# A change to a kernel

A Trainium2 kernel in raw Bass. Each change is traced through the code before it is run; then its result is given, and at the end why.

## The inputs

From the reference program:

~~~python
D_MODEL = 1024
BATCH = 1
SEQ = 512
DEPTH = 2
GRID_W = 64
CTX_LEN = 256
CHUNK = 128
A_GROUPS = 4
A_W = D_MODEL // 2
A_GROUP_DIM = A_W // A_GROUPS
B_HEAD_DIM = 64
B_W = D_MODEL // 2
B_HEADS = B_W // B_HEAD_DIM
WIN_H = 8
WIN_W = 16
MIX_IN = 2 * A_W + 3 * B_W
MIX_OUT = A_W + B_W
CONV_K = 31
CONV_W = D_MODEL
FFN = 4 * D_MODEL
N_EVEN = (DEPTH + 1) // 2
N_ODD = DEPTH // 2
EPS = 1e-6
NEG = -1e30
CHUNK_2 = 64
Q_BLOCK = 128
N_A_LAYERS = DEPTH // 2
N_B_LAYERS = DEPTH - N_A_LAYERS
HEAD_DIM = 64
FOX_HEADS = D_MODEL // HEAD_DIM
DIFF_HEADS = D_MODEL // (2 * HEAD_DIM)
DIFF_V_DIM = 2 * HEAD_DIM
D_FF = 2816
CONV_WIDTH = 3
ROPE_THETA = 10000.0
LN_EPS = 1e-5
RMS_EPS = 1e-5
DN_ALPHA = (2 * DEPTH) ** 0.25
DN_BETA = (8 * DEPTH) ** -0.25
_drawn_inputs = setup_inputs
def setup_inputs(seed=0):
    out = dict(first_inputs(seed))
    for name, value in second_inputs(seed + 1).items():
        if name != "x":
            out[name + "_2"] = value
    return out
def setup_inputs(seed=0):
    import zlib
    import numpy as np
    out = dict(_drawn_inputs(seed))
    spreads = {}
    factors = {'ctx': 83.264,
     'ln_v_g': 23.121,
     'b_sp': 10.768,
     'rpb': 64.0,
     'b_pw1': 8.0,
     'b_dw': 7.974,
     'ln_c_g': 5.343,
     'ln_c_b': 8.0,
     'b_pw2': 8.0,
     'b_lambda_2': 3.184,
     'b_subln_g_2': 83.556,
     'ffn_conv_b_2': 6.414,
     'c_ctx': 8.0}
    for name, (base, spread) in spreads.items():
        noise = np.random.default_rng([zlib.crc32(name.encode()), seed]).standard_normal(out[name].shape)
        drawn = base * np.exp(spread * noise) if base else spread * noise
        out[name] = __import__('jax').numpy.asarray(drawn.astype(out[name].dtype))
    for name, factor in factors.items():
        out[name] = (out[name] * factor).astype(out[name].dtype)
    return out
~~~

## The kernel

This version passes the check below. Parts that the changes do not touch are left out, as marked.

~~~python
import concourse.bass as bass
from concourse import mybir
from contextlib import ExitStack
F32 = mybir.dt.float32
F32R = mybir.dt.float32r
ALU = mybir.AluOpType
ACT = mybir.ActivationFunctionType
AX = mybir.AxisListType
ALPHA = (2 * 2) ** 0.25
NPLACE = 8
NRAW = 5
NEGV = -1e30
EPS = (1e-6, 1e-5)
# ... lines 14 to 19 left out
VC = {}
_at = 0
for _n, _w in VEC_LAYOUT:
    VC[_n] = _at
    _at += _w
NVEC = _at
# ... lines 26 to 30 left out
    def inc(self, *key, by=1):
        self.n += by
        self.at[key] = self.n
        return self.h, by
    def also(self, *key):
        self.at[key] = self.n
    def of(self, *key):
        return self.h, self.at[key] if Signal.sure else self.at.get(key, 0)
    def past(self, *key):
        return self.h, self.at.get(key, 0)
    def now(self):
        return self.h, self.n
# ... lines 43 to 45 left out
    def wait_ge(self, h, v):
        if self.had.get(id(h), 0) < v:
            self.e.wait_ge(h, v)
            self.had[id(h)] = v
class Counting:
    def then_inc(self, h, by):
        return self
    def wait_ge(self, h, v):
        return self
    def matmul(self, *a, **k):
        return self
# ... lines 57 to 59 left out
def program(nc, I, out):
    ctx = ExitStack()
    with ctx:
# ... lines 63 to 78 left out
        X = sb("X", [128, 8, 512])
        HHI = sb("HHI", [128, 8, 512], F32R)
        hofs = base[0]
        HLO = sb("HLO", [128, 8, 512], F32R)
# ... lines 83 to 98 left out
        ST = at("ST", [128, 3, 4, 540], F32, gofs + 6528)
        QV = at("QV", [128, 4, 1024], F32, qofs)
        ACC = sb("ACC", [128, 2048])
        VEC = sb("VEC", [128, NVEC])
# ... lines 103 to 105 left out
        MOD = sb("MOD", [128, 96])
        MODC = sb("MODC", [128, 16])
        AB = sb("AB", [128, 64])
        SM = sb("SM", [128, 64])
        CM = sb("CM", [128, 128])
        NRM = sb("NRM", [128, 48])
# ... lines 112 to 115 left out
        T = [at(f"T{i}", [128, 512], F32, sofs + 2048 * i)[:, :] for i in range(14)]
        S1, S2 = [at(f"S{i + 1}", [128, 512], F32, sofs + 2048 * (14 + i)) for i in range(2)]
        PS = [ctx.enter_context(nc.psum_tensor(f"PS{i}", [128, 512], F32)) for i in range(8)]
        def V(name, i=0, p=128):
            return VEC[0:p, VC[name] + i:VC[name] + i + 1]
        chunks, weights = [], []
        mods_behind = {}
        stage = {}
# ... lines 124 to 223 left out
        l_st = [signal(f"l_st{s}") for s in range(3)]
        l_sw = [signal(f"l_sw{s}") for s in range(2)]
        l_out = [signal(f"l_out{s}") for s in range(3)]
        gemm, stat, spread, mvec, msum, score, trans, pv, conv, row = [
            signal("p_" + n) for n in ("gemm", "stat", "spread", "mvec", "msum", "score", "trans", "pv", "conv", "row")]
        whi, aev, square, affine, ex, put, half_a, small_a, diag = [
            signal("a_" + n) for n in ("whi", "ev", "square", "affine", "exp", "put", "hi", "small", "diag")]
        wlo, dev, total, norm, centred, hlo, ff, mod, mcol, ab, soft, tile, tap, small_d = [
            signal("d_" + n) for n in ("wlo", "ev", "total", "norm", "centred", "hlo", "ff", "mod", "mcol", "ab", "soft", "tile",
                                       "tap", "small")]
        one, bias, pad, masked, taps = [signal("g_" + n) for n in ("one", "bias", "pad", "masked", "taps")]
        HALF = (slice(0, 256), slice(256, 512))
        GB = (0, 1, 2, 5, 6)
        where = {}
# ... lines 238 to 247 left out
        VF = [t[:, :] for t in T[0:4]]
# ... lines 249 to 265 left out
        BIAS_AT = [[] for _ in range(17)]
        for _n in range(8, 24):
            _p, _v, _o = BIAS[_n - 8]
            BIAS_AT[4 * _p + (0, 2, 3)[_v]].append(_n)
        CO, WD = Q1, VC["w_dw"]
# ... lines 271 to 276 stand in the diff
        PTB = at_t("PTB", [128, 4, 512], 7 * 2048)
        PTBS = [PTB, ACC[:, :].rearrange("p (j q) -> p j q", j=4)]
        SB = SM[:, 24:56]
        FOX_UNITS = []
# ... lines 281 to 292 left out
        ZC = [T[3], T[4], T[5], T[12], T[13]]
        GI = [(gi, mm) for gi, (g0, cnt) in enumerate(GRP) for mm in range(cnt)]
        RC, RS = T[12], T[13]
        LC = [[T[0], T[1]], [T[2], T[3]]]
        LD = [T[4], T[5]]
# ... lines 298 to 329 left out
        def ready_all(sig, *key):
            return lambda k, half: [(sig, key + (k,))]
        def ready_half(tr):
            def f(k, half):
                return [(hlo, (tr, k, h)) for h in ((0, 1) if half is None else (half,))]
            return f
        def src_of(hi, lo, ready, order=range(8)):
            return (lambda k: (hi[:, order[k], :], lo[:, order[k], :])), ready
        def mcol_of(l, which):
            return lambda m: MOD[:, 48 * l + 8 * which + m:48 * l + 8 * which + m + 1]
        NG = VC["norm_g"]
        def spec(mean, ecol, A, B, halves=True, keep=True, mods=None):
# ... lines 342 to 346 left out
        TR = {
# ... lines 348 to 361 left out
        def tensor(pe):
            free = {b: [] for b in range(8)}
            rot, ring = [0], [GB]
            def next_bank():
                rot[0] += 1
                return ring[0][rot[0] % len(ring[0])]
            def opened(b):
                for s, key in free[b]:
                    pe.wait_ge(*s.of(*key))
# ... lines 371 to 399 left out
            def lead(us, src, by, half=None, bs=None, mids=None):
                bs = bs or [next_bank() for _ in us]
                s0 = HALF[half].start if half is not None else 0
                w = 256 if half is not None else 512
                for k in range(8):
                    for b, (n, c0, M, key) in zip(bs, us):
                        if k == 0:
                            pe.wait_ge(*wlo.of(n))
                            if half != 1:
                                opened(b)
                        ins = three(PS[b][0:M, s0:s0 + w], n, c0, M, k, src, half, k == 7)
                    if mids and k in mids:
                        mids[k]()
                ins.then_inc(*gemm.inc("lead", us[0][3], half))
                for b, (n, c0, M, key) in zip(bs, us):
                    where[key] = b
                    gemm.also(*key)
                    gemm.also("w", n)
                    free[b] = [(by, key)]
                return bs
# ... lines 420 to 442 left out
            def ones_sum(o, x, start):
                return pe.e.matmul(o, x, ONE[:, 0:1], start=start, stop=True, skip_group_check=True)
            def spread_out(b, c, j, n, o=0):
                for q in range(n):
                    ins = pe.e.matmul(PS[b][:, o + q * 128:o + (q + 1) * 128],
                                      NRM[:, c + j + q:c + j + q + 1].to_broadcast([128, 128]), IDT[:, :], start=True, stop=True)
                return ins
            def stats(tr, half):
                q0 = 2 * half
# ... lines 452 to 502 left out
            def tail(tr, name, n0, src, pair, end=False, begun=False):
                if not begun:
                    if pair:
                        lead([(n0, 0, 128, (name, 0, None)), (n0, 128, 128, (name, 1, None))], src, dev)
                    else:
                        feat(n0, 0, src, (name, 0, None), dev)
                        feat(n0, 128, src, (name, 1, None), dev)
                    feat(n0 + 1, 0, src, (name, 2, None), dev)
                    feat(n0 + 1, 128, src, (name, 3, None), dev)
                for half in (0, 1):
                    for m in range(4, 8):
                        mid, at_k = None, None
                        if half and m == 4:
                            mid, at_k = lambda: stats(tr, 0), 3
                        if half and m == 6:
                            mid, at_k = lambda: spreads(tr, 0), 2
                        feat(n0 + m // 2, m % 2 * 128, src, (name, m, half), dev, half=half, mid=mid, at_k=at_k)
                    gemm.also("free", tr, half)
                if end:
                    stats(tr, 1)
# ... lines 523 to 709 left out
            def ffn(l, tr, after):
                n = stage["ffn%d" % l]
                h = src_of(HHI, HLO, ready_half(tr))
                for qd in range(4):
                    name = ("f", l, qd)
                    gemm.also("gfree", l, qd)
                    g = src_of(GHI, GLO, ready_all(ff, "g", l, qd))
# ... lines 717 to 723 left out
                    if qd == 3:
                        tail(after, ("o", l), n, g, False)
                    else:
                        pairs(("o", l, qd), n, 4, g, dev)
                    n += 4
                gemm.also("gdone", l)
            ffn(0, "t0", "t1")
            n = stage["pw1"]
# ... lines 732 to 749 stand in the diff
                feat(n + m, 0, h, ("glu", m, 0), ff)
# ... lines 751 to 783 stand in the diff
            h = src_of(HHI, HLO, ready_half("t3"))
            head("t3", [(n, 0, 16, ("gate",))], [(n + 1, 128 * u, 128, ("fq", u)) for u in range(2)], h, dev, n + 2)
            for u in range(2):
                free[where["fq", u]] = [(aev if u else dev, ("fq", u))]
# ... lines 788 to 790 left out
            na = stage["aout"]
            src = src_of(GHI, GLO, ready_all(soft, "bout"))
            def between():
# ... lines 794 to 799 left out
                for k in range(6):
                    for m in range(3):
                        if k == 0:
                            where["aout", m, None] = next_bank()
                            opened(where["aout", m, None])
# ... lines 805 to 1026 left out
        def scalar(act):
# ... lines 1028 to 1034 left out
            def ahead(n):
                while made[0] <= reach(n):
                    split(made[0])
                    made[0] += 1
            def copy(key, dst, M=128, N=512, name=None, func=ACT.Copy, s0=0, view=lambda x: x, **kw):
                act.wait_ge(*gemm.of(*key))
                act.e.activation(dst, view(PS[where[key]][0:M, s0:s0 + N]), func, **kw).then_inc(*aev.inc(*(name or key)))
            def feed(tr, m, half):
                sl = slice(0, 512) if half is None else HALF[half]
# ... lines 1044 to 1055 left out
            def apply(tr, half, k):
                sp, sl = TR[tr], HALF[half]
# ... lines 1058 to 1077 left out
            def tail(tr, name, n, evac=None, begun=False):
                for m in range(4):
                    if m % 2 == 0 and not (begun and m == 0):
                        ahead(n + m // 2)
                    if evac:
                        evac(m, None)
                    feed(tr, m, None)
                ahead(n + 2)
                for m in range(4, 8):
                    if evac:
                        evac(m, 0)
                    feed(tr, m, 0)
                for m in range(4, 8):
                    if m == 6:
                        ahead(n + 3)
                    if m >= 6:
                        apply(tr, 0, 2 * m - 12)
                        apply(tr, 0, 2 * m - 11)
                    if evac:
                        evac(m, 1)
                    feed(tr, m, 1)
                for k in range(4, 8):
                    apply(tr, 0, k)
# ... lines 1101 to 1181 left out
            for i in range(20):
# ... lines 1183 to 1204 left out
                if i >= 16:
# ... lines 1206 to 1208 left out
                    act.e.activation(HHI[:, g, :], UT[:, g, :], ACT.Copy).then_inc(*half_a.inc("a", g))
            tail("t0", "wout", stage["wout"], begun=True)
            def ffn(l, tr, after):
                n = stage["ffn%d" % l]
                for qd in range(4):
# ... lines 1214 to 1216 left out
                    for m in range(8):
# ... lines 1218 to 1222 left out
                        copy((name, m), T[q % 3], name=("z", l, q))
# ... lines 1224 to 1227 left out
                        act.e.activation(GHI[:, m, :], T[3 + q % 3], ACT.Copy).then_inc(*half_a.inc("g", l, q))
                    n += 4
                    if qd == 3:
                        tail(after, ("o", l), n)
# ... lines 1232 to 1235 left out
            ffn(0, "t0", "t1")
            n = stage["pw1"]
            def glu(m):
                if m >= 3:
                    act.wait_ge(*ff.of("glu", m - 3, 0))
# ... lines 1241 to 1252 stand in the diff
                ahead(n + m)
                glu(m)
                if m >= 4:
                    squares(m - 4)
# ... lines 1257 to 1287 stand in the diff
            act.wait_ge(*small_d.of("fmin"))
            act.e.activation(CTS[0:16, :], CTS[0:16, :], ACT.Exp).then_inc(*small_a.inc("fexp"))
            act.wait_ge(*small_a.now())
            act.e.activation(CTS[0:16, :], CTS[0:16, :], ACT.Ln, bias=1.0).then_inc(*small_a.inc("fln"))
            act.wait_ge(*gemm.of("gdone", 1))
            copy(("fq", 1), G1[:, 1, :], scale=-0.125)
            ahead(n + 2)
            copy(("fk", 1), G2[:, 1, :])
# ... lines 1296 to 1304 left out
            act.wait_ge(*hlo.of("t3", 7, 1))
# ... lines 1306 to 1312 left out
            def b_put(i, o):
# ... lines 1314 to 1318 left out
                act.e.activation(PTBS[o][:, 0:t + 1, t * 128:(t + 1) * 128], s, ACT.Copy).then_inc(*put.inc("b", i, o))
# ... lines 1320 to 1448 left out
        def vector(dve):
# ... lines 1450 to 1478 left out
            def ahead(n):
                modulate(n)
                while made[0] <= reach(n):
                    split(made[0])
                    made[0] += 1
            def copy(key, dst, *w, M=128, N=512, scale=None, view=lambda x: x):
                dve.wait_ge(*gemm.of(*key))
                for s, k in w:
                    dve.wait_ge(*s.of(*k))
                if scale is None:
                    ins = dve.e.tensor_copy(dst, view(PS[where[key]][0:M, 0:N]))
                else:
                    ins = dve.e.tensor_scalar(dst, PS[where[key]][0:M, 0:N], scale, None, ALU.mult)
                ins.then_inc(*dev.inc(*key))
            def newton(v, y, a, name):
                dve.wait_ge(*norm.now())
                dve.e.tensor_scalar(y.bitcast(mybir.dt.int32), v.bitcast(mybir.dt.int32), -0.5, 1597463007.0,
                                    ALU.mult, ALU.add).then_inc(*norm.inc(*name, "guess"))
                for r in range(3):
                    dve.wait_ge(*norm.now())
                    dve.e.tensor_tensor(a, y, y, ALU.mult).then_inc(*norm.inc(*name, r, 0))
                    dve.wait_ge(*norm.now())
                    dve.e.scalar_tensor_tensor(out=a, in0=a, scalar=-0.5, in1=v, op0=ALU.mult, op1=ALU.mult).then_inc(
                        *norm.inc(*name, r, 1))
                    dve.wait_ge(*norm.now())
                    dve.e.scalar_tensor_tensor(out=y, in0=a, scalar=1.5, in1=y, op0=ALU.add, op1=ALU.mult).then_inc(
                        *norm.inc(*name, r, 2))
                norm.also(*name, "y")
# ... lines 1507 to 1509 left out
                dve.e.tensor_scalar(v, PS[b][:, 0:n], 1.0 / nfeat, EPS[ecol], ALU.mult, ALU.add).then_inc(*norm.inc(*name, "read"))
                newton(v, NRM[:, c + 4:c + 4 + n], NRM[:, c + 8:c + 8 + n], name)
            def stats(tr, half):
                q0, c = 2 * half, 24 * half
                v, y, a2, mu = (NRM[:, c + 4 * j:c + 4 * j + 2] for j in range(4))
# ... lines 1515 to 1518 left out
                    dve.e.tensor_scalar(mu, PS[3][:, 4 + q0:6 + q0], 1.0 / 1024, None, ALU.mult).then_inc(*norm.inc(tr, half, "mean"))
                    dve.wait_ge(*norm.now())
                    dve.e.tensor_tensor(a2, mu, mu, ALU.mult).then_inc(*norm.inc(tr, half, "square"))
# ... lines 1522 to 1530 left out
            def feed(tr, m, half):
                sl = slice(0, 512) if half is None else HALF[half]
# ... lines 1533 to 1539 left out
                        dve.e.tensor_tensor(S1[:, :], X[:, 0, :], X[:, 1, :], ALU.add).then_inc(*total.inc(tr, "mean", 1))
# ... lines 1541 to 1543 left out
                        dve.e.tensor_tensor(S1[:, sl], S1[:, sl], X[:, m, sl], ALU.add).then_inc(*total.inc(tr, "mean", m, half))
# ... lines 1545 to 1547 left out
            def low(tr, half, k):
                sl = HALF[half]
# ... lines 1550 to 1558 left out
                ins.then_inc(*hlo.inc(tr, k, half))
            def apply(tr, half, k):
                sp, b, sl = TR[tr], (4, 7)[half], HALF[half]
                q = 8 * half + k
                if sp["mods"] and k == 0 and half == 0:
# ... lines 1564 to 1568 left out
                    dve.e.scalar_tensor_tensor(out=AB[:, 16:24], in0=MOD[:, c:c + 8], scalar=1.0, in1=VEC[:, g0:g0 + 8],
                                               op0=ALU.add, op1=ALU.mult).then_inc(*ab.inc(tr))
                    dve.wait_ge(*ab.now())
                t = CT[q % 4]
                dve.wait_ge(*spread.of(tr, half))
                if q >= 4:
                    dve.wait_ge(*affine.of(tr, *divmod(q - 4, 8), "h" if sp["halves"] else "x"))
                else:
                    dve.wait_ge(*affine.past(before_of(tr), 1, 4 + q, "h"))
                if sp["mods"]:
                    dve.wait_ge(*(hlo.of(tr, (q - 4) % 8, (q - 4) // 8) if q >= 4 else hlo.past(before_of(tr), 4 + q, 1)))
                if sp["mean"]:
                    dve.e.tensor_tensor(t, X[:, k, sl], PS[b][:, 256:512], ALU.subtract).then_inc(*centred.inc(tr, half, k, "c"))
                    dve.wait_ge(*centred.now())
                    dve.e.tensor_tensor(t, t, PS[b][:, 0:256], ALU.mult).then_inc(*centred.inc(tr, half, k))
                else:
                    if sp["keep"]:
                        t = X[:, k, sl]
                    dve.e.scalar_tensor_tensor(out=t, in0=X[:, k, sl], scalar=sp["A"](k), in1=PS[b][:, 0:256], op0=ALU.mult,
                                               op1=ALU.mult).then_inc(*centred.inc(tr, half, k))
                lag = 1 if sp["mean"] else 2
                if sp["halves"]:
# ... lines 1591 to 1595 left out
            def head(tr, n):
                stats(tr, 1)
                for k in range(8):
                    apply(tr, 1, k)
                columns()
                ahead(n)
# ... lines 1602 to 1612 stand in the diff
                ahead(n + 2)
                for m in range(4, 8):
                    piece(m, 0)
                stats(tr, 0)
                piece(4, 1)
                piece(5, 1)
                for m in (6, 7):
                    apply(tr, 0, 2 * m - 12)
                    apply(tr, 0, 2 * m - 11)
                    piece(m, 1)
                if end:
                    stats(tr, 1)
                for k in range(4, 8):
                    apply(tr, 0, k)
                ahead(n + 3)
            def gated(tr, name, gate, n_bank=512):
                def upd(m, half):
                    w = 512 if half is None else 256
                    sl = slice(0, 512) if half is None else HALF[half]
                    dve.wait_ge(*gemm.of(name, m, half))
                    dve.wait_ge(*dev.now())
                    dve.e.scalar_tensor_tensor(out=X[:, m, sl], in0=PS[where[name, m, half]][:, 0:w], scalar=gate(m), in1=X[:, m, sl],
# ... lines 1635 to 1637 left out
            def scaled(tr, name, al):
                def upd(m, half):
                    w = 512 if half is None else 256
                    sl = slice(0, 512) if half is None else HALF[half]
                    dve.wait_ge(*gemm.of(name, m, half))
                    dve.wait_ge(*dev.now())
                    dve.wait_ge(*hlo.now())
                    dve.wait_ge(*affine.past(before_of(tr) if tr else "", 1, 7, "x"))
# ... lines 1646 to 1650 left out
            dve.e.tensor_tensor(SC[:, :], SM[:, 0:16], VEC[:, VC["c"]:VC["c"] + 16], ALU.mult).then_inc(*mcol.inc("sc"))
            for k in range(1, 8):
                dve.wait_ge(*square.of("x0", k))
                dve.wait_ge(*total.now())
                dve.e.tensor_tensor(S2[:, :], S2[:, :], SQ[k % 4], ALU.add).then_inc(*total.inc("x0", k))
# ... lines 1656 to 1797 left out
            def ffn(l, tr, after):
                n = stage["ffn%d" % l]
                for qd in range(4):
# ... lines 1801 to 1803 left out
                    for m in range(8):
# ... lines 1805 to 1817 left out
                        dve.e.tensor_tensor(GLO[:, m, :], y, GHI[:, m, :], ALU.subtract).then_inc(*ff.inc("g", l, qd, m))
# ... lines 1819 to 1821 left out
                    else:
                        for m in range(8):
# ... lines 1824 to 1828 left out
                            dve.e.scalar_tensor_tensor(out=X[:, m, :], in0=PS[where[("o", l, qd), m]][:, :], scalar=mcol_of(l, 5)(m),
                                                       in1=X[:, m, :], op0=ALU.mult, op1=ALU.add).then_inc(*dev.inc(("o", l, qd), m))
# ... lines 1831 to 1833 left out
            def glu(m):
                dve.wait_ge(*aev.of("glu", m, 1))
                dve.wait_ge(*gemm.of("glu", m, 0))
                dve.wait_ge(*pad.of(1))
                if m >= 4:
                    dve.wait_ge(*l_st[(m - 2) % 3].of(m - 2))
                    assert (2, 7) not in todo
                dve.e.scalar_tensor_tensor(out=YP[m][:, 15:527], in0=PS[where["glu", m, 0]][:, :], scalar=V("b_pw1", m), in1=T[m % 3],
                                           op0=ALU.add, op1=ALU.mult).then_inc(*ff.inc("glu", m, 0))
# ... lines 1843 to 1845 left out
            def one_tap(m, j):
                c = VC["w_dc"] + 31 * m + j
                c = VEC[:, c:c + 1]
                if j == 0:
                    dve.wait_ge(*ff.of("glu", m, 0))
                    dve.e.tensor_scalar(CO[:, m, :], YP[m][:, 0:512], c, V("b_dw", m), ALU.mult, ALU.add).then_inc(*tap.inc(m, j))
                else:
                    dve.wait_ge(*tap.of(m, j - 1))
                    dve.e.scalar_tensor_tensor(out=CO[:, m, :], in0=YP[m][:, j:j + 512], scalar=c, in1=CO[:, m, :], op0=ALU.mult,
                                               op1=ALU.add).then_inc(*tap.inc(m, j))
            def some(count):
                for _ in range(count):
                    if todo:
                        x = ([x for x in todo if x[0] != order[0]] or todo)[0]
# ... lines 1860 to 1880 stand in the diff
            head("t1", n)
            dve.wait_ge(*gemm.of("gdone", 0))
            glu(0)
            glu(1)
            for m in range(2, 8):
                ahead(n + m)
# ... lines 1887 to 1940 stand in the diff
            dve.wait_ge(*gemm.of("gate"))
            dve.wait_ge(*ff.of("g", 1, 3, 7))
            dve.e.tensor_scalar(LF[0:16, :], PS[where["gate",]][0:16, :], V("b_f", 0, 16), None, ALU.add).then_inc(*dev.inc("gate"))
            dve.wait_ge(*dev.now())
# ... lines 1945 to 1948 left out
            dve.e.scalar_tensor_tensor(out=LF[0:16, :], in0=LF[0:16, :], scalar=0.0, in1=CTS[0:16, :], op0=ALU.min,
                                       op1=ALU.subtract).then_inc(*small_d.inc("logsig"))
# ... lines 1951 to 1953 left out
            copy(("fq", 0), G1[:, 0, :], (gemm, ("gdone", 1)), scale=-0.125)
            ahead(n + 2)
            copy(("fk", 0), G2[:, 0, :])
# ... lines 1957 to 2099 left out
                dve.e.tensor_copy(OS[o], PS[3][:, :]).then_inc(*soft.inc("copy", p, o))
# ... lines 2101 to 2161 left out
        def gpsimd(pool):
            pool.e.memset(ONE[:, :], 1.0).then_inc(*one.inc(0))
            pool.wait_ge(*hlo.of("cx", 7))
            pool.wait_ge(*total.of("cx", 7))
            pool.e.memset(BH[:, 8, :], 0.0).then_inc(*bias.inc("zero"))
            for n in range(24):
# ... lines 2168 to 2170 left out
                for x, j in enumerate(TILES[(0, 1, 3)[v]]):
                    B = BH[:, n % 8, 128 * x:128 * x + 128]
                    M = MK[:, 32 * v + 16 * x:32 * v + 16 * x + 16]
                    B = B.rearrange("p (e r c) -> p e r c", e=2, c=8)
                    M = M.rearrange("p (e c) -> p e c", e=2).unsqueeze(2).to_broadcast([128, 2, 8, 8])
                    pool.e.tensor_tensor(B, M, B, ALU.subtract).then_inc(*bias.inc(n))
            pool.wait_ge(*gemm.of("gdone", 0))
            pool.wait_ge(*hlo.of("t1", 7, 1))
            for y in (YA[:, :, 0:15], YA[:, :, 527:544], YB[:, 0:15], YB[:, 527:544]):
                pool.e.memset(y, 0.0).then_inc(*pad.inc(1))
            for a in range(4):
                d = IDT[:, 32 * a:32 * a + 32]
                if a == 0:
                    pool.e.tensor_copy(DG[:, :], d).then_inc(*taps.inc("diag", a))
                else:
                    pool.wait_ge(*taps.now())
                    pool.e.tensor_tensor(DG[:, :], DG[:, :], d, ALU.add).then_inc(*taps.inc("diag", a))
            pool.wait_ge(*taps.now())
# ... lines 2189 to 2195 stand in the diff
            pool.wait_ge(*l_cm.of(0))
            for i in range(32):
                for o in (0, 1):
                    hh, t = i // 4 * 2 + o, 3 - i % 4
                    pool.wait_ge(*l_ck[hh % 6].of(hh))
# ... lines 2201 to 2204 left out
        def sync(sp):
            def fetch(i):
# ... lines 2207 to 2209 left out
                if i >= 8 and BEFORE[i] is not None:
                    sig, key = USE[BEFORE[i]]
                    sp.wait_ge(*sig.of(*key))
                place, done = (FIRST[i - 4], l_first[i - 4]) if 4 <= i < 8 else (RAW[RAWAT[i]], raw[RAWAT[i]])
                for a, m, src in pieces:
                    dst = place[:, :] if nk == 0 else place[:, 0:nk * n].rearrange("p (k c) -> p k c", c=n)[:, :, a:a + m]
                    sp.e.dma_start(dst, src).then_inc(*done.inc(i, by=16))
            def load(sig, dst, src, *key):
                sp.e.dma_start(dst, src).then_inc(*sig.inc(*(key or (0,)), by=16))
# ... lines 2219 to 2226 left out
            sp.wait_ge(*mvec.of(4))
# ... lines 2228 to 2234 left out
            def swap(key):
                q, src = ROPES.index(key), (G1 if key[0] == "dq" else G2)[:, key[1], :]
                sp.wait_ge(*aev.of(*key))
                if q >= 2:
                    sp.wait_ge(*ff.of("rope", q - 2))
# ... lines 2240 to 2243 left out
            swaps = {}
            for c, key in [(0, ("dk", 0)), (0, ("dk", 4)), (1, ("dq", 0)), (1, ("dq", 4))] + [u[:2] for u in DIFF_UNITS]:
                if key[0] != "dv":
                    swaps.setdefault(weights[stage["diff"] + c][0] + NRAW, []).append(key)
            stacks = {weights[stage["pw1"] + m][0] + NRAW: m for m in range(2, 8)}
# ... lines 2249 to 2255 stand in the diff
                            *l_st[m % 3].inc(m, by=16))
            i = 12
            cut = {"bh": weights[stage["wout"]][0] + NRAW + 1, "cm": weights[stage["wout"] + 1][0] + NRAW + 1}
            while i < len(chunks):
                if i == cut["bh"]:
                    sp.wait_ge(*bias.of(23))
                    load(l_cm, CM[:, :], I["cmask"])
                if i == weights[stage["diff"] - 3][0] + NRAW:
                    sp.wait_ge(*small_a.of("silu", 0, 21))
                    sp.wait_ge(*ff.of("c", 0, 2, 5))
# ... lines 2266 to 2274 left out
            sp.wait_ge(*affine.of("t7", 0, 7, "x"))
            load(l_out[0], outs[:, :, HALF[0]], X[:, :, HALF[0]])
            for c in range(2):
                sp.wait_ge(*affine.of("t7", 1, 4 * c + 3, "x"))
                load(l_out[1 + c], outs[:, 4 * c:4 * c + 4, HALF[1]], X[:, 4 * c:4 * c + 4, HALF[1]])
            for s in l_out:
                sp.wait_ge(*s.of(0))
# ... lines 2282 to 2302 left out
def kernel(**inputs):
# ... lines 2304 to 2314 left out
    parts = {
# ... lines 2316 to 2330 left out
        "eps": np.tile(np.array([[1e-6, 1e-5]], f32), (128, 1)),
# ... lines 2332 to 2368 left out
    I = {k[3:]: nc.dram_tensor(k, v.shape, mybir.dt.from_np(v.dtype), kind="ExternalInput").ap() for k, v in arrays.items()}
# ... lines 2370 to 2373 left out
~~~

## The check

Each version is built for the chip and then run in the instruction-level simulator with its race detector on. The run must end, and the outputs must be finite and agree with the reference within bounds. A version can fail by a data race, a semaphore race, a deadlock, NaN or inf, wrong values, a read of memory that it has not written, or a refusal by the build. The simulator fills memory that was never written with NaN and refuses most reads of bytes that still belong to an earlier tile.

## Change 1, to the kernel above

~~~diff
--- before.py
+++ after.py
@@ -271,6 +271,7 @@
         YB = at_t("YB", [128, 544], 12 * 2048)
         YP = [YA[:, 0, :], YA[:, 1, :]] + [YA[:, 2, :], YB[:, :]] * 3
         CV_TAPS, CV_ORDER = (31, 31, 8), (2, 3, 4, 0, 1, 5, 6, 7)
+        CZ, CR = [[T[b + q // 2][:, 256 * (q % 2):256 * (q % 2) + 256] for q in range(4)] for b in (3, 0)]
         CV_SQ = {m: T[6 + q % 4] for q, m in enumerate(CV_ORDER)}
         WB = [ACC[:, 1024 * i:1024 * i + 1024].rearrange("p (g b c) -> p g b c", g=4, b=8) for i in range(2)]
         LF, CTS, CKB, LB = T[0], T[1], [T[2], T[11], T[12], T[13], S1[:, :], S2[:, :]], T[3:7]
@@ -732,18 +733,23 @@
             h = src_of(HHI, HLO, ready_half("t1"))
             head("t1", [(n, 128 * u, 128, ("glu", 0, u)) for u in range(2)], [(n + 1, 128 * u, 128, ("glu", 1, u)) for u in range(2)],
                  h, ff, n + 2)
-            def taps_of(m):
-                b = where["cv", m] = next_bank()
-                opened(b)
-                pe.wait_ge(*taps.of(m))
-                pe.wait_ge(*l_st[m % 3].of(m))
+            def taps_of(m, half=None, mid=None):
+                if half != 1:
+                    b = where["cv", m] = next_bank()
+                    opened(b)
+                    pe.wait_ge(*taps.of(m))
+                    pe.wait_ge(*l_st[m % 3].of(m))
+                b = where["cv", m]
+                s0, w = (0, 512) if half is None else (256 * half, 256)
                 q0 = 2 if m == 2 else 0
                 for q in range(q0, 8):
                     for g in range(4):
-                        ins = pe.e.matmul(PS[b][32 * g:32 * g + 32, :], WB[m % 2][:, g, q, :], ST[:, m % 3, g, 4 * q:4 * q + 512],
-                                          start=q == q0, stop=q == 7, skip_group_check=True)
-                ins.then_inc(*conv.inc(m))
-                free[b] = [(dev, ("cv", m))]
+                        ins = pe.e.matmul(PS[b][32 * g:32 * g + 32, s0:s0 + w], WB[m % 2][:, g, q, :],
+                                          ST[:, m % 3, g, 4 * q + s0:4 * q + s0 + w], start=q == q0, stop=q == 7, skip_group_check=True)
+                    if mid and q == 4:
+                        mid()
+                ins.then_inc(*conv.inc(m, half))
+                free[b] = [(dev, ("cv", m, half))]
             for u in range(2):
                 free[where["glu", u, 1]] = [(aev, ("glu", u, 1))]
             for m in range(2, 8):
@@ -751,33 +757,38 @@
                 feat(n + m, 128, h, ("glu", m, 1), aev)
                 if m >= 4:
                     taps_of(m - 2)
-            taps_of(6)
+            def sums_cv(half):
+                opened(3)
+                for m in (6, 7):
+                    pe.wait_ge(*dev.of("cv", m, half))
+                    for t in (2 * half, 2 * half + 1):
+                        ones_sum(PS[3][:, 4 + t:5 + t], CO[:, m, t * 128:(t + 1) * 128], False)
+                    pe.wait_ge(*square.of("cv", m, half))
+                    for t in (2 * half, 2 * half + 1):
+                        ins = ones_sum(PS[3][:, t:t + 1], CV_SQ[m][:, t * 128:(t + 1) * 128], False)
+                ins.then_inc(*stat.inc("cv", half))
+                free[3] = [(norm, ("cv", half, "read"))]
+            def spread_cv(half):
+                b, c = (4, 7)[half], 24 * half
+                pe.wait_ge(*norm.of("cv", half, "y"))
+                opened(b)
+                spread_out(b, c, 4, 2)
+                spread_out(b, c, 12, 2, 256).then_inc(*spread.inc("cv", half))
+                free[b] = [(centred, ("cv", half, 7, 1))]
+            taps_of(6, 0)
             pe.wait_ge(*total.of("cv", 5))
             opened(3)
             for t in range(4):
                 ones_sum(PS[3][:, t:t + 1], S2[:, t * 128:(t + 1) * 128], t == 0)
             for t in range(4):
                 ones_sum(PS[3][:, 4 + t:5 + t], S1[:, t * 128:(t + 1) * 128], False)
-            taps_of(7)
-            for m in (6, 7):
-                pe.wait_ge(*dev.of("cv", m))
-                for t in range(4):
-                    ones_sum(PS[3][:, 4 + t:5 + t], CO[:, m, t * 128:(t + 1) * 128], False)
-                pe.wait_ge(*square.of("cv", m))
-                for t in range(4):
-                    ins = ones_sum(PS[3][:, t:t + 1], CV_SQ[m][:, t * 128:(t + 1) * 128], False)
-            ins.then_inc(*stat.inc("cv"))
-            free[3] = [(norm, ("cv", "read"))]
-            pe.wait_ge(*norm.of("cv", "mean"))
-            opened(7)
-            spread_out(7, 0, 12, 4).then_inc(*spread.inc("cv", "mean"))
-            free[7] = [(centred, ("cv", 7, 0))]
-            pe.wait_ge(*norm.of("cv", "y"))
-            opened(4)
-            spread_out(4, 0, 4, 4).then_inc(*spread.inc("cv"))
-            free[4] = [(centred, ("cv", 7, 1))]
-            n, h = stage["pw2"], src_of(HHI, HLO, ready_all(hlo, "cv"))
-            lead([(n + m // 2, m % 2 * 128, 128, ("pw2", m, None)) for m in range(4)], h, dev)
+            taps_of(7, 0)
+            taps_of(6, 1, lambda: sums_cv(0))
+            taps_of(7, 1, lambda: spread_cv(0))
+            n, h = stage["pw2"], src_of(HHI, HLO, ready_half("cv"))
+            us = [(n + m // 2, m % 2 * 128, 128, ("pw2", m, None)) for m in range(4)]
+            bs = lead(us, h, dev, 0, mids={0: lambda: sums_cv(1), 5: lambda: spread_cv(1)})
+            lead(us, h, dev, 1, bs)
             tail("t2", "pw2", n, h, True, begun=True)
             ffn(1, "t2", "t3")
             n = stage["fox"]
@@ -1241,12 +1252,25 @@
                 copy(("glu", m, 1), T[m % 3], func=ACT.Sigmoid, bias=V("b_pw1", 8 + m))
             head("t1", n)
             act.wait_ge(*ff.of("sq", 0, 31))
-            def squares(q):
-                m = CV_ORDER[q]
-                act.wait_ge(*(tap.of(m, 30) if m < 2 else dev.of("cv", m)))
+            def squares(q, half=None):
+                m, sl = CV_ORDER[q], slice(0, 512) if half is None else HALF[half]
+                act.wait_ge(*(tap.of(m, 30) if m < 2 else dev.of("cv", m, half)))
                 if q >= 4:
                     act.wait_ge(*total.of("cv", CV_ORDER[q - 4]))
-                act.e.activation(CV_SQ[m], CO[:, m, :], ACT.Square).then_inc(*square.inc("cv", m))
+                act.e.activation(CV_SQ[m][:, sl], CO[:, m, sl], ACT.Square).then_inc(*square.inc("cv", m, half))
+            def biased(k):
+                act.wait_ge(*ab.of("gb"))
+                act.e.activation(X[:, k, :], X[:, k, :], ACT.Identity, bias=AB[:, 24 + k:25 + k]).then_inc(*affine.inc("cv", k, "b"))
+            def cv_out(half, k):
+                q, sl = 8 * half + k, HALF[half]
+                act.wait_ge(*centred.of("cv", half, k, 1))
+                if q >= 4:
+                    act.wait_ge(*hlo.of("cv", (q - 4) % 8, (q - 4) // 8))
+                act.e.activation(CR[q % 4], CZ[q % 4], ACT.Silu, scale=V("ln_c_g", k), bias=V("ln_c_b", k)).then_inc(
+                    *affine.inc("cv", half, k, "x"))
+                act.wait_ge(*affine.now())
+                act.wait_ge(*gemm.of("glu", 7, 1))
+                act.e.activation(HHI[:, k, sl], CR[q % 4], ACT.Copy).then_inc(*affine.inc("cv", half, k, "h"))
             glu(0)
             glu(1)
             for m in range(2, 8):
@@ -1257,31 +1281,23 @@
             squares(4)
             squares(5)
             ahead(n + 8)
-            squares(6)
-            squares(7)
+            for k in (0, 1, 2):
+                biased(k)
+            squares(6, 0)
+            for k in (3, 4, 5):
+                biased(k)
+            squares(7, 0)
+            for k in (6, 7):
+                biased(k)
+            squares(6, 1)
+            cv_out(0, 0)
+            squares(7, 1)
+            for k in range(1, 8):
+                cv_out(0, k)
             for k in range(8):
-                act.wait_ge(*centred.of("cv", k, 1))
-                if k >= 3:
-                    act.wait_ge(*hlo.of("cv", k - 3))
-                act.e.activation(T[k % 3], T[3 + k % 3], ACT.Silu, scale=V("ln_c_g", k), bias=V("ln_c_b", k)).then_inc(
-                    *affine.inc("cv", k, "x"))
-                act.wait_ge(*affine.now())
-                act.wait_ge(*gemm.of("glu", 7, 1))
-                act.e.activation(HHI[:, k, :], T[k % 3], ACT.Copy).then_inc(*affine.inc("cv", k, "h"))
-            def pw2_out(m, half):
-                w, s = (512, 0) if half is None else (256, 0)
-                q = m if half in (None, 0) else m + 4
-                if q < 3:
-                    act.wait_ge(*hlo.of("cv", 7))
-                if q >= 3:
-                    p = q - 3
-                    act.wait_ge(*dev.of("x", "t2", *((p, None) if p < 4 else (p, 0) if p < 8 else (p - 4, 1))))
-                if q == 0:
-                    act.wait_ge(*ab.of("gb"))
-                copy(("pw2", m, half), T[q % 3][:, 0:w], N=w, func=ACT.Identity, scale=mcol_of(1, 2)(m), bias=AB[:, 24 + m:25 + m],
-                     name=("pw2z", m, half))
-            tail("t2", "pw2", stage["pw2"], pw2_out, begun=True)
-            act.wait_ge(*dev.of("x", "t2", 7, 1))
+                cv_out(1, k)
+            ahead(stage["pw2"] + 1)
+            tail("t2", "pw2", stage["pw2"], begun=True)
             ffn(1, "t2", "t3")
             n = stage["fox"]
             head("t3", n)
@@ -1602,11 +1618,13 @@
                 columns()
                 ahead(n + 1)
                 columns()
-            def tail(tr, name, n, upd, end=False, begun=False):
+            def tail(tr, name, n, upd, end=False, begun=False, soon=False):
                 def piece(m, half):
                     upd(m, half)
                     feed(tr, m, half)
                 for m in range(4):
+                    if soon and m == 1:
+                        ahead(n + 1)
                     if m % 2 == 0 and not (begun and m == 0):
                         ahead(n + m // 2)
                     piece(m, None)
@@ -1860,21 +1878,22 @@
                         todo.remove(x)
                         order[0] = x[0]
                         one_tap(*x)
-            def out_of(m):
-                dve.wait_ge(*conv.of(m))
+            def out_of(m, half=None):
+                sl = slice(0, 512) if half is None else HALF[half]
+                dve.wait_ge(*conv.of(m, half))
                 if m == 2:
                     dve.wait_ge(*tap.of(2, CV_TAPS[2] - 1))
-                    dve.e.tensor_tensor(CO[:, m, :], CO[:, m, :], PS[where["cv", m]][:, :], ALU.add).then_inc(*dev.inc("cv", m))
+                    dve.e.tensor_tensor(CO[:, m, :], CO[:, m, :], PS[where["cv", m]][:, :], ALU.add).then_inc(*dev.inc("cv", m, None))
                     return
-                dve.e.tensor_scalar(CO[:, m, :], PS[where["cv", m]][:, :], V("b_dw", m), None, ALU.add).then_inc(*dev.inc("cv", m))
+                dve.e.tensor_scalar(CO[:, m, sl], PS[where["cv", m]][:, sl], V("b_dw", m), None, ALU.add).then_inc(*dev.inc("cv", m, half))
             def totals(m):
                 if m == 2:
                     return
-                dve.wait_ge(*(tap.of(m, 30) if m < 2 else dev.of("cv", m)))
-                dve.wait_ge(*(dev.of("cv", 2) if m == 3 else total.now()))
+                dve.wait_ge(*(tap.of(m, 30) if m < 2 else dev.of("cv", m, None)))
+                dve.wait_ge(*(dev.of("cv", 2, None) if m == 3 else total.now()))
                 a, b = (CO[:, 2, :], CV_SQ[2]) if m == 3 else (S1[:, :], S2[:, :])
                 dve.e.tensor_tensor(S1[:, :], a, CO[:, m, :], ALU.add).then_inc(*total.inc("cv", m, "mean"))
-                dve.wait_ge(*square.of("cv", m))
+                dve.wait_ge(*square.of("cv", m, None))
                 dve.e.tensor_tensor(S2[:, :], b, CV_SQ[m], ALU.add).then_inc(*total.inc("cv", m))
                 if m == 3:
                     total.also("cv", 2)
@@ -1887,54 +1906,66 @@
                 some(9)
                 glu(m)
                 if m >= 4:
-                    some(8)
+                    some(8 if m < 7 else 100)
+                    if m == 7:
+                        totals(0)
+                        totals(1)
                     out_of(m - 2)
-                    if m < 7:
-                        totals(m - 2)
-            some(100)
-            for m in (0, 1, 5):
-                totals(m)
+                    totals(m - 2)
+            dve.e.tensor_tensor(AB[:, 24:32], VEC[:, VC["b_pw2"]:VC["b_pw2"] + 8], MOD[:, 64:72], ALU.mult).then_inc(*ab.inc("gb"))
             ahead(n + 8)
-            out_of(6)
-            out_of(7)
-            v, y, a2, mu = (NRM[:, 4 * j:4 * j + 4] for j in range(4))
-            dve.wait_ge(*stat.of("cv"))
-            dve.wait_ge(*spread.of("t1", 1))
-            dve.e.tensor_scalar(mu, PS[3][:, 4:8], 1.0 / 1024, None, ALU.mult).then_inc(*norm.inc("cv", "mean"))
-            dve.wait_ge(*norm.now())
-            dve.e.tensor_tensor(a2, mu, mu, ALU.mult).then_inc(*norm.inc("cv", "square"))
-            dve.wait_ge(*norm.now())
-            dve.e.scalar_tensor_tensor(out=v, in0=PS[3][:, 0:4], scalar=1.0 / 1024, in1=a2, op0=ALU.mult,
-                                       op1=ALU.subtract).then_inc(*norm.inc("cv", "read"))
-            dve.wait_ge(*norm.now())
-            dve.e.tensor_scalar(v, v, EPS[0], None, ALU.add).then_inc(*norm.inc("cv", "eps"))
-            newton(v, y, a2, ("cv",))
-            def cv_low(k):
-                dve.wait_ge(*affine.of("cv", k, "h"))
-                dve.e.tensor_tensor(HLO[:, k, :], T[k % 3], HHI[:, k, :], ALU.subtract).then_inc(*hlo.inc("cv", k))
-            for k in range(8):
-                t = T[3 + k % 3]
-                dve.wait_ge(*spread.of("cv", "mean"))
-                if k >= 3:
-                    dve.wait_ge(*affine.of("cv", k - 3, "x"))
-                dve.e.tensor_tensor(t, CO[:, k, :], PS[7][:, :], ALU.subtract).then_inc(*centred.inc("cv", k, 0))
+            def cv_stats(half):
+                q0, c = 2 * half, 24 * half
+                v, y, a2, mu = (NRM[:, c + 4 * j:c + 4 * j + 2] for j in range(4))
+                dve.wait_ge(*stat.of("cv", half))
+                dve.wait_ge(*spread.of("t1", half))
+                dve.e.tensor_scalar(mu, PS[3][:, 4 + q0:6 + q0], 1.0 / 1024, None, ALU.mult).then_inc(*norm.inc("cv", half, "mean"))
+                dve.wait_ge(*norm.now())
+                dve.e.tensor_tensor(a2, mu, mu, ALU.mult).then_inc(*norm.inc("cv", half, "square"))
+                dve.wait_ge(*norm.now())
+                dve.e.scalar_tensor_tensor(out=v, in0=PS[3][:, q0:q0 + 2], scalar=1.0 / 1024, in1=a2, op0=ALU.mult,
+                                           op1=ALU.subtract).then_inc(*norm.inc("cv", half, "read"))
+                dve.wait_ge(*norm.now())
+                dve.e.tensor_scalar(v, v, EPS[0], None, ALU.add).then_inc(*norm.inc("cv", half, "eps"))
+                newton(v, y, a2, ("cv", half))
+            def cv_low(q):
+                half, k = divmod(q, 8)
+                dve.wait_ge(*affine.of("cv", half, k, "h"))
+                dve.e.tensor_tensor(HLO[:, k, HALF[half]], CR[q % 4], HHI[:, k, HALF[half]], ALU.subtract).then_inc(
+                    *hlo.inc("cv", k, half))
+            def cv_norm(q):
+                half, k = divmod(q, 8)
+                b, sl, t = (4, 7)[half], HALF[half], CZ[q % 4]
+                dve.wait_ge(*spread.of("cv", half))
+                if q >= 4:
+                    dve.wait_ge(*affine.of("cv", (q - 4) // 8, (q - 4) % 8, "x"))
+                dve.e.tensor_tensor(t, CO[:, k, sl], PS[b][:, 256:512], ALU.subtract).then_inc(*centred.inc("cv", half, k, 0))
                 dve.wait_ge(*centred.now())
-                dve.wait_ge(*spread.of("cv"))
-                dve.e.tensor_tensor(t, t, PS[4][:, :], ALU.mult).then_inc(*centred.inc("cv", k, 1))
-                if k >= 2:
-                    cv_low(k - 2)
-            cv_low(6)
-            cv_low(7)
-            dve.e.tensor_tensor(AB[:, 24:32], VEC[:, VC["b_pw2"]:VC["b_pw2"] + 8], MOD[:, 64:72], ALU.mult).then_inc(*ab.inc("gb"))
+                dve.e.tensor_tensor(t, t, PS[b][:, 0:256], ALU.mult).then_inc(*centred.inc("cv", half, k, 1))
+            out_of(6, 0)
+            out_of(7, 0)
+            cv_stats(0)
+            out_of(6, 1)
+            cv_norm(0)
+            out_of(7, 1)
+            cv_norm(1)
+            cv_low(0)
+            for q in range(2, 16):
+                if q == 4:
+                    cv_stats(1)
+                cv_norm(q)
+                cv_low(q - 1)
+            cv_low(15)
             def pw2_add(m, half):
                 w = 512 if half is None else 256
                 sl = slice(0, 512) if half is None else HALF[half]
-                q = m if half in (None, 0) else m + 4
-                dve.wait_ge(*aev.of("pw2z", m, half))
+                dve.wait_ge(*gemm.of("pw2", m, half))
+                dve.wait_ge(*affine.of("cv", 7, "b"))
                 dve.wait_ge(*dev.now())
-                dve.e.tensor_tensor(X[:, m, sl], X[:, m, sl], T[q % 3][:, 0:w], ALU.add).then_inc(*dev.inc("pw2", m, half))
+                dve.e.scalar_tensor_tensor(out=X[:, m, sl], in0=PS[where["pw2", m, half]][:, 0:w], scalar=mcol_of(1, 2)(m),
+                                           in1=X[:, m, sl], op0=ALU.mult, op1=ALU.add).then_inc(*dev.inc("pw2", m, half))
                 dev.also("x", "t2", m, half)
-            tail("t2", "pw2", stage["pw2"], pw2_add, begun=True)
+            tail("t2", "pw2", stage["pw2"], pw2_add, begun=True, soon=True)
             ffn(1, "t2", "t3")
             n = stage["fox"]
             head("t3", n)
@@ -2189,7 +2220,7 @@
             pool.wait_ge(*msum.of(1, 2))
             for m in range(2, 8):
                 if m >= 4:
-                    pool.wait_ge(*conv.of(m - 2))
+                    pool.wait_ge(*conv.of(m - 2, None))
                 w = VEC[:, WD + 32 * m:WD + 32 * m + 32].unsqueeze(2).to_broadcast([128, 32, 32])
                 pool.e.tensor_tensor(WB[m % 2].rearrange("p g b c -> p (g b) c"), DG[:, :].unsqueeze(1).to_broadcast([128, 32, 32]), w,
                                      ALU.mult).then_inc(*taps.inc(m))
@@ -2249,7 +2280,7 @@
             def stack(m):
                 sp.wait_ge(*ff.of("glu", m, 0))
                 if m >= 5:
-                    sp.wait_ge(*conv.of(m - 3))
+                    sp.wait_ge(*conv.of(m - 3, None))
                 for g in range(4):
                     for a in range(4):
                         sp.e.dma_start(ST[32 * a:32 * a + 32, m % 3, g, :], YP[m][32 * g:32 * g + 32, a:a + 540]).then_inc(
~~~

### Trace

1. Hunks in diff order.
- H1: `CZ` = halves of T3, T4; `CR` = halves of T0, T1.
- H2 (PE): `taps_of` gains `half`, `mid`; keys `conv(m, half)`, `free[b]`.
- H3 (PE): `sums_cv` (PS3), `spread_cv` (PS4/PS7), new order, `lead` per half with `mids`.
- H4 (ACT): `squares` per half, `biased` (writes X), `cv_out` (CR, HHI).
- H5 (ACT): new order, `pw2_out` and a trailing `dev` wait removed, one `ahead` added.
- H6 (DVE): `tail` gains `soon`.
- H7 (DVE): `out_of`, `totals` keys.
- H8 (DVE): totals moved, "gb" earlier, `cv_stats`, `cv_norm`, `cv_low`, `pw2_add` reads PSUM.
- H9, H10: key renames on Pool and SP.

2. Banks. The ring GB is (0, 1, 2, 5, 6). `taps_of(6, 0)` takes position p, `taps_of(7, 0)` takes p+1. The first `lead` takes four: p+2, p+3, p+4 and p+5 = p, the bank of cv 6. Its `opened` waits `dev("cv", 6, 1)`, set by the last `taps_of(6, 1)`. The tail's next bank is cv 7's, freed on `dev("cv", 7, 1)`. Both reuses are ordered.

3. Does half 1 of a conv bank collide with the read of half 0? DVE `out_of(6, 0)` waits `conv.of(6, 0)` and reads `PS[where["cv", 6]][:, 0:256]`. PE order: taps(6,0), eight `ones_sum`, taps(7,0), taps(6,1). In `taps_of`, `opened` and the waits sit under `if half != 1:`, so taps(6,1) opens with no wait.
- PE waits between taps(6,0) and taps(6,1): `total.of("cv", 5)`, `opened(3)`, and in taps(7,0) `opened(b)`, `taps.of(7)`, `l_st[1].of(7)`.
- `total("cv", 5)` is raised at m = 7 of the DVE loop, before `out_of(6, 0)`.
- `opened(b)` at p+1 waits on an earlier reader of that bank (five allocations back, a glu evacuation), also earlier.
- `taps.of(7)`: Pool waits `conv.of(5, None)`. `l_st(7)`: SP waits `ff("glu", 7, 0)` and `conv.of(4, None)`. None follows `out_of(6, 0)`.
- The first wait on `dev.of("cv", 6, 0)` is in `sums_cv(0)`, the `mid`, run after q == 4.

So the 20 matmuls q = 0..4, g = 0..3 write columns 256:512 of that bank on all four quadrants with no order against DVE's read of columns 0:256. The Trainium skill, PSUM page, states that two engines on one bank × quadrant collide even on disjoint columns, and that the guard must be by bank. No printed line closes this: a PSUM bank conflict.

4. Same question for cv 7. `taps_of(7, 1)` follows `sums_cv(0)`, which waits `dev.of("cv", 7, 0)`. The read is finished first.

5. Written bits in PS3. The first `ones_sum` has `start` (t == 0) and clears the bank; the other seven columns overwrite and set their bits. `sums_cv` uses `False` throughout and accumulates on columns 0:2, 4:6, then 2:4, 6:8. `sums_cv(1)` runs `opened(3)` on `norm("cv", 0, "read")`, the last PS3 read of `cv_stats(0)`; `norm.now()` orders the mean read before it. Values and order hold.

6. Conv halves: `start=q == q0` on half 1 clears bits, not data, and half 0 is complete. ST index at q = 7, s0 = 256: 28 + 256 + 256 = 540, the row length. In bounds.

7. `spread_cv`: `y` is NRM c+4:c+6, `mu` is c+12:c+14. `spread_out(b, c, 4, 2)` fills columns 0:256 with rstd, `(b, c, 12, 2, 256)` fills 256:512 with the mean. `cv_norm` subtracts `[:, 256:512]` and multiplies by `[:, 0:256]`. The layouts agree. Half 1 uses c = 24, highest column 37 of 48.

8. `lead` per half. Half 0 writes columns 0:256, half 1 columns 256:512 of the same banks. `gemm.also(*key)` runs twice, so the final count is half 1's, and `pw2_add(m, None)` waits for both. The body of `three` is left out.

9. Deadlock? Following the chain:
- `sums_cv(0)` needs `dev(6,0)`, `dev(7,0)` and both squares; DVE gives them first, ACT needs only "gb" and `total`, both raised earlier.
- `spread_cv(0)` inside taps(7,1) needs `cv_stats(0)`, which comes before `out_of(6, 1)`. Met.
- `cv_norm(0)` waits `spread(0)`; ACT runs squares(6,1), cv_out(0,0), squares(7,1); DVE's `out_of(7, 1)` follows `cv_norm(0)`. No cycle.
- `lead` k = 0 needs `hlo(0,0)` from `cv_low(0)`, and `wlo.of(n+1)`. That split must come from `ahead(n + 8)` or an earlier `ahead`; `reach` is left out.
- `sums_cv(1)` after k = 0 feeds `cv_stats(1)` at q == 4. PE needs `hlo(k, 0)` up to k = 5 (`cv_low(5)` at q = 6), then `spread_cv(1)` feeds `cv_norm(8)`.
- k = 7 needs `cv_low(7)`, issued after `cv_norm(8)`, whose spread came at k = 5. Met.

No cycle in the printed lines.

10. Totals reorder at m = 7: `totals(0)`, `totals(1)`, `out_of(5)`, `totals(5)`. ACT `squares(3)` (m = 0) at loop trip 7 waits `tap(0, 30)`, produced by `some(100)` after `glu(7)`. `squares(4)` waits `total("cv", 2)`, `squares(5)` waits `dev("cv", 5, None)`. The S1/S2 order 3, 4, 0, 1, 5 ends on key 5, which PE waits for.

11. CZ and CR reuse. `cv_norm(q)` waits `affine(q-4, "x")` before overwriting CZ; `cv_out` waits `hlo(q-4)` before overwriting CR. T0, T1 last held sigmoid outputs read by DVE `glu`, followed through DVE waits before `centred`. CV_SQ lies in T6..T9, apart from both.

12. `biased(k)` rewrites X after `ab.of("gb")`, which DVE raises after its t1 applies and the `hlo` chain. The arithmetic X + b·gate + PS·gate equals the old form, and `MOD[:, 64:72]` is `mcol_of(1, 2)` (48 + 16). `pw2_add` waits `affine("cv", 7, "b")`, a count covering all eight. The "gb" product moved earlier; the wait covering MOD there is left out.

13. Removed: `act.wait_ge(*dev.of("x", "t2", 7, 1))` guarded T0..T2 against `pw2_add`, which no longer reads T. ACT's next T writes follow `gemm` results built on `hlo("cv", 7, 1)`. Bank release `dev("pw2", ...)` is now raised by the actual PSUM reader.

14. Weighing. The one fault in the printed lines is step 3: PE writes the cv 6 bank while DVE's read of its other half is unordered, and the missing order holds on every schedule. Bounds, bits, values and wait cycles close. Remaining doubts are the unseen `reach` and the wait covering MOD, and whether the detector tracks by bank. The forecast is a data race by PSUM bank conflict.

Verdict before the run: it fails with a data race (chance of passing: 30 in 100).

### Result

The version failed with a data race.

~~~text
PsumBankConflict: PSUM bank conflict (core 0): PE WRITE(PS2) and the earlier DVE READ(PS2) both use PSUM bank 2, partitions 0-31, and nothing orders them: the earlier instruction is DVE instruction #742 and engine PE is only synchronized with DVE instructions through #739.
Prior Instruction I-5179 : DVE TensorScalarPtr wait:S[p_conv]>=5 out=[dt.float32@Q1_72_set+3072:[[4096, 128], [1, 256]]] in=[dt.float32@PS2_set:[[512, 128], [1, 256]], dt.float32@VEC_88_set+492:[[950, 128], [1, 1]]] op0=AluOpType.add reverse0=False op1=AluOpType.bypass reverse1=False apply_transpose=False is_tensor_scalar_addr=False is_scalar_tensor_tensor=False is_tensor_tensor_scan=False negate_second_output=False  update:S[d_ev]++1
Current Instruction I-13911 :  PE Matmult out=[dt.float32@PS2_set+256:[[512, 32], [1, 256]]] in=[dt.float32@ST_85_set+256:[[6480, 128], [1, 256]], dt.float32@ACC_87_set:[[2048, 128], [1, 32]]] start_tensor_calc=True stop_tensor_calc=False tile_size=(128, 32) tile_position=(0, 0) 
~~~

## Trying a fix

Step 3 found it: DVE #742, waiting `p_conv`>=5 and writing at +3072 (6*512), is `out_of(6, 0)`; the PE write at PS2+256 is `taps_of(6, 1)`. PE knows DVE only through #739. Half 1 must wait for half 0's `dev` count before its first matmul.

~~~diff
--- before.py
+++ after.py
@@ -741,4 +741,6 @@
                     pe.wait_ge(*l_st[m % 3].of(m))
                 b = where["cv", m]
+                if half == 1:
+                    pe.wait_ge(*dev.of("cv", m, 0))
                 s0, w = (0, 512) if half is None else (256 * half, 256)
                 q0 = 2 if m == 2 else 0
~~~

The wait puts the DVE read of half 0 before every half 1 matmul in that bank. It cannot close a cycle: `out_of(6, 0)` needs only `conv(6, 0)`, already raised, and DVE work before it asks nothing of the later taps. For cv 7 the wait repeats one already taken in `sums_cv(0)`. No signal count changes. The halved `lead` banks are read only after both halves. Remaining risk lies in left-out lines, such as `reach` and the wait covering MOD, and in faults this one hid. Chance of passing: 84 in 100.

The patched version passed the check.

The run confirms that one wait of PE on `dev.of("cv", m, 0)` orders the read before half 1 of the bank; the patched version was not run on a chip. The patch cures the fault. It gives up the overlap of the first 20 matmuls of cv 6's half 1 with DVE's read of half 0, which one shared bank forbids anyway. For cv 7 the wait adds nothing, since `sums_cv(0)` took it. The printed lines show no other place to mend.

## Why change 1 failed

The deciding rule is in the message and in the Trainium skill, PSUM page: two engines on one bank × quadrant collide even on disjoint columns. A chip would be harmed when the two overlap, with `PSUM_COLLISION` and mostly wrong data for the reader (not run).

Before the change each m filled its bank in one pass, `conv.inc(m)` came last, and `opened` guarded the next writer.

The trace in hindsight. The forecast was right, and step 3 decided it. One detail of step 3 is miscounted. With likely one bank per `feat` (its body is left out), the allocations before cv 7 run back through cv 6, cv 5, `("glu", 7, 1)`, `("glu", 7, 0)` and cv 4, so five back is cv 4, released by `dev("cv", 4, None)`, not a glu evacuation. That count is also raised before `out_of(6, 0)`, so the step's conclusion stands. Step 10 likely names the wrong producer of `tap(0, 30)`. The loop asks for 6 * 9 + 3 * 8 = 78 taps before `glu(7)`, and `CV_TAPS` sums to 70, so the tap is likely issued before `some(100)`; the lines that fill `todo` are left out. The wait is met either way. Steps 8 and 9 rested on left-out lines (`three`, `reach`), step 12 on the wait covering MOD. The message settles that the detector tracks by bank. The patched version differs from the failing one only in `taps_of`, so the doubts on `reach` and the wait covering MOD close for the simulator.

To carry over. When a matmul group is split into column halves of one PSUM bank and another engine evacuates the first half, check that the read and every write of the second half are ordered, one before the other, by a direct wait or a chain of waits. Otherwise the halves need different banks, or at least different quadrants; disjoint columns in one bank × quadrant still collide.
